# A change to a kernel

A Trainium2 kernel in raw Bass. Each change is traced through the code before it is run; then its result is given, and at the end why.

## The inputs

From the reference program:

~~~python
D_MODEL = 1024
BATCH = 1
SEQ = 256
DEPTH = 2
HEAD_DIM = 64
HEADS_A = 8
HEADS_B = 8
HEADS_C = 8
WIDTH = HEADS_A * HEAD_DIM
N_BRANCH = 3
ROPE_DIM = HEAD_DIM // 4
ROPE_THETA = 500000.0
MOBA_BLOCK = 256
MOBA_TOPK = 3
MOBA_Q_CHUNK = 32
IDX_HEADS = 8
IDX_DIM = 64
DSA_TOPK_MAX = 256
Q_BLOCK = 128
RMS_EPS = 1e-6
SECTION_SIZES = (
    WIDTH, WIDTH, WIDTH, WIDTH,
    WIDTH, WIDTH, WIDTH, WIDTH,
    WIDTH, WIDTH, WIDTH, WIDTH,
    IDX_HEADS * IDX_DIM, IDX_DIM, IDX_HEADS,
    HEADS_C,
    N_BRANCH * D_MODEL,
)
D_IN = sum(SECTION_SIZES)
SPLIT_POINTS = tuple(int(v) for v in np.cumsum(SECTION_SIZES)[:-1])
CTX_LEN = 256
GRID_W = 64
D_FF = 2816
N_MOD = 9
EPS = 1e-6
ROPE_BASE = 10000.0
MLA_HEADS = 8
MLA_NOPE = 64
MLA_ROPE = 32
MLA_V = 64
MLA_Q_LORA = 384
MLA_KV_LORA = 256
CONV_CH = 512
CONV_WIDTH = 31
GQA_HEADS = 8
GQA_KV_HEADS = 2
NA_HEADS = 8
WIN_H = 8
WIN_W = 16
EVEN_KV_COLS = MLA_KV_LORA + MLA_ROPE
EVEN_CONV_OFF = EVEN_KV_COLS + MLA_Q_LORA
def setup_inputs(seed=0):
    out = dict(first_inputs(seed))
    for name, value in second_inputs(seed + 1).items():
        if name != "x":
            out[name + "_2"] = value
    return out
def setup_inputs(seed=0):
    import zlib
    import numpy as np
    out = dict(_drawn_inputs(seed))
    spreads = {}
    factors = {'norm_gain': 3.953,
     'l0_mod_b_2': 3.499,
     'l0_ffn1_norm_2': 8.0,
     'l0_mix_norm_2': 8.0,
     'l0_mla_q_norm_2': 8.0,
     'l0_mla_w_uq_2': 3.094,
     'l0_mla_kv_norm_2': 8.0,
     'l0_mla_q_gain_2': 8.0,
     'l0_mla_k_gain_2': 8.0,
     'l0_conv_glu_b_2': 28.393,
     'l0_conv_dw_b_2': 27.893,
     'l0_conv_ln_g_2': 36.499,
     'l0_conv_ln_b_2': 41.616,
     'l0_ffn2_norm_2': 8.0,
     'l1_mod_b_2': 4.111,
     'l1_ffn1_norm_2': 8.0,
     'l1_mix_norm_2': 8.0,
     'l1_gqa_q_gain_2': 8.0,
     'l1_gqa_k_gain_2': 21.458,
     'l1_na_q_gain_2': 8.0,
     'l1_na_k_gain_2': 23.554,
     'l1_na_rpb_2': 64.0,
     'l1_ffn2_norm_2': 32.73}
    for name, (base, spread) in spreads.items():
        noise = np.random.default_rng([zlib.crc32(name.encode()), seed]).standard_normal(out[name].shape)
        drawn = base * np.exp(spread * noise) if base else spread * noise
        out[name] = __import__('jax').numpy.asarray(drawn.astype(out[name].dtype))
    for name, factor in factors.items():
        out[name] = (out[name] * factor).astype(out[name].dtype)
    return out
~~~

## The kernel

This version passes the check below. Parts that the changes do not touch are left out, as marked.

~~~python
from contextlib import ExitStack, contextmanager
import numpy as np
import concourse.bass as bass
from concourse import mybir
from concourse.alu_op_type import AluOpType as ALU
ACT = mybir.ActivationFunctionType
F32 = mybir.dt.float32
F32R = mybir.dt.float32r
BF16 = mybir.dt.bfloat16
AX_X = mybir.AxisListType.X
P = 128
D = 1024
KD = D // P
SEQ = 256
# ... lines 15 to 36 left out
BANKS = 8
ROTATING = 6
BANK = 512
PARTS = 4
LAG = 3
GROUPS = 4
# ... lines 43 to 86 left out
        for at, kind in ((0, "mean"), (1, "center"), (2, "square"), (3, "var"), (4, "invert"), (5, "scale")):
            out[at].append((kind, 0, 0))
        for i, at in enumerate((6, 7, 8, 9)):
            out[at].append(("tanh", 0, i))
        for i, at in enumerate((7, 8, 9, 10)):
            out[at].append(("gate", 0, i))
        for piece, at in enumerate((5, 6, 12, 13)):
# ... lines 94 to 98 left out
        for piece, at in enumerate((6, 7, 16, 17)):
# ... lines 100 to 107 left out
        for kind, l, _ in sum(fillers(nm), []):
# ... lines 109 to 152 left out
    at, out = 0, {}
# ... lines 154 to 161 left out
LATE, _ = columns([("rot_pair", P), ("cos64", 256), ("sin64", 256), ("cos32", 256), ("sin32", 256), ("window", 512)])
# ... lines 163 to 178 left out
    def __init__(self, before=None):
        self.before = before
        self.labels, self.strides, self.turns, self.banks = {}, {}, {}, {}
class Engine:
    def __init__(self, book, sems):
        self.book, self.sems = book, sems
# ... lines 185 to 187 left out
    def step(self, sem, label=None):
        n = self.count[sem.name] = self.count.get(sem.name, 0) + 1
        self.last = (sem.name, n, self.loop_name)
        for name in (label, self.next_label):
            if name is not None:
                assert name not in self.book.labels, name
                self.book.labels[name] = self.last
        self.next_label = None
        if self.loop_name is None:
            return n
        return self.turn * self.stride(self.loop_name, sem.name) + n
    def name_last(self, label):
        self.book.labels[label] = self.last
    def name_next(self, label):
        self.next_label = label
    def stride(self, loop, sem):
        return self.book.before.strides[loop, sem] if self.book.before else 1
    def at(self, label, shift=0, it=None):
        sem, n, loop = self.book.before.labels[label]
        if loop is None:
            return self.sems[sem], n
        stride = self.stride(loop, sem)
        if it is None and loop == self.loop_name:
            return self.sems[sem], self.turn * stride + (n + shift * stride)
        return self.sems[sem], n + (self.book.before.turns[loop] - 1 if it is None else it) * stride
    def new(self, label, shift=0, it=None):
        if self.book.before is None:
            return False
        sem, n, loop = self.book.before.labels[label]
        if self.loop_name is not None:
            return loop == self.loop_name or self.seen.get(sem, 0) < n
        value = self.at(label, shift, it)[1]
        if self.seen.get(sem, 0) >= value:
            return False
        self.seen[sem] = value
        return True
    @contextmanager
    def loop(self, engine, name, turns, first=0):
        before = dict(self.count)
# ... lines 227 to 230 left out
        self.book.turns[name] = turns
        for sem, n in self.count.items():
            stride = n - before.get(sem, 0)
            self.book.strides[name, sem] = stride
# ... lines 235 to 237 left out
def program(nc, book, weights, d_const, d_late, d_param, d_cond, d_x, d_ctx, d_bias, d_out):
# ... lines 239 to 250 left out
    with ExitStack() as ctx:
        def sb(name, shape):
            return ctx.enter_context(nc.sbuf_tensor(name, shape, F32))
# ... lines 254 to 275 left out
        rs = sb("rs", [P, BANK])
        stat = sb("stat", [P, 4, 12])
        cond = sb("cond", [P, 2, D])
        products = ctx.enter_context(nc.sbuf_tensor("products", [P, D], BF16))
# ... lines 280 to 283 left out
        psum = ctx.enter_context(nc.psum_tensor("psum", [P, BANKS, BANK], F32))
        sems = {n: ctx.enter_context(nc.semaphore(n)) for n in SEMAPHORES}
        (attended, combined, copied, exponentiated, piece_multiplied, gated,
         hidden_written, weights_rounded, weights_split, ffn_added, mixer_added, modulated, multiplied, normed,
         partnered, probs_ready, projected, rooted, roped, scales_prepared,
         shifted, squared, summed, tap_added, tap_multiplied, cleared, normalised) = sems.values()
# ... lines 290 to 300 left out
        def C(name):
            at, n = CONST[name] if name in CONST else (SHARED + LATE[name][0], LATE[name][1])
            return cst[:, at:at + n]
# ... lines 304 to 309 left out
            def take(self, *shape, area=0):
                n = int(np.prod(shape))
                v = slab[:, self.at[area]:self.at[area] + n]
                self.at[area] += n
                assert self.at[area] <= AREAS[area][1], (area, self.at)
                if len(shape) == 2:
                    v = v.rearrange("p (a b) -> p a b", a=shape[0])
                if len(shape) == 3:
                    v = v.rearrange("p (a b c) -> p a b c", a=shape[0], b=shape[1])
                return v
# ... lines 320 to 368 left out
        s2.at[0] = y_at
# ... lines 370 to 384 left out
        probs2 = slab[:, low_at:low_at + 6 * BANK].rearrange("p (a b) -> p a b", a=3)
        probsT2 = slab[:, y_at:y_at + 4 * BANK].rearrange("p (a b) -> p a b", a=2)
# ... lines 387 to 393 left out
        probs3 = s3.take(3, 2 * BANK)
        g_bias = s3.take(2 * HEADS, SEQ, area=1)
        probsT3 = s3.take(2, 2 * BANK, area=1)
# ... lines 397 to 473 left out
        NORM_N = {nm: SEQ if nm in ("b1.0", "b1.1", "b2.1.n2") else TOK for nm in BEFORE}
# ... lines 475 to 487 left out
        def head_norms(nm):
# ... lines 489 to 492 left out
            if nm == "b2.0.lora":
# ... lines 494 to 498 left out
                return pieces, [[2], [0, 1], [3, 4, 5]], C("lora_scale"), m_roots[:, 0, :]
            if nm == "b2.0.heads":
# ... lines 501 to 506 left out
                return pieces, [[4], [5], [0], [6], [1], [7], [2], [8], [3], [9]], C("heads_scale"), m_roots[:, 1, :]
# ... lines 508 to 517 left out
        def piece_number(nm, half, i=0):
            return piece_of[start[f"{nm}_first"][0]] + half * PIECES + i
        def tile_number(nm, half, t=0):
            return (2 * FFNS.index(nm) + half) * KH + t
        def piece_chunk(nm, half, i):
            if i < 2 * KH and half:
                return chunks_of[f"{nm}_in1"][i // 2]
            if i < 2 * KH:
                return chunks_of[f"{nm}_in0"][i // 2 - 2] if i >= PARTS else start[f"{nm}_{('first', 'second')[i // 2]}"][0]
# ... lines 527 to 558 left out
        def _(sp):
            E = Engine(book, sems)
# ... lines 561 to 564 left out
            for c, s in enumerate(stage_of):
# ... lines 566 to 568 left out
                base = k + sum(n for (s2_, n, _), a in zip(plan, np.cumsum([0] + [n for _, n, _ in plan])[:-1])
# ... lines 570 to 573 left out
                if c in ROTARY_AT:
                    l, m = ROTARY_AT[c]
                    copied_label, _, view = rotary_tile(l, m)
# ... lines 577 to 580 left out
                    else:
                        before = "partners.zero"
                    if E.new(before if before == "partners.zero" else before + "'"):
                        sp.wait_ge(*E.at(before if before == "partners.zero" else before + "'"))
# ... lines 585 to 598 left out
                for n in range(len(PE_CONV)):
                    if c == start["b2.0.taps"][0] + n:
# ... lines 601 to 603 left out
                        for j in range(4):
                            w = min(REACH, YW - j)
                            for g in range(GROUPS):
# ... lines 607 to 622 left out
        def _(pe):
            E = Engine(book, sems)
            state = dict(c=0, bank=0, o=0, rotating=BANKS)
            occupant = {}
            def take(label, rotating=None, fixed=None):
                rotating = rotating or state["rotating"]
                b = state["bank"] % rotating if fixed is None else fixed
                if fixed is None:
                    state["bank"] = (b + 1) % rotating
                if b in occupant:
                    if E.new(occupant[b] + "'"):
                        pe.wait_ge(*E.at(occupant[b] + "'"))
                occupant[b] = label
                book.banks[label] = b
                return psum[:, b, :]
# ... lines 638 to 644 left out
            def product(out, lhsT, rhs, k, n):
                return nc.tensor.matmul(out, lhsT, rhs, start=(k == 0), stop=(k == n - 1))
            def features(nm, c, w, cols, rhs, N, tiles, first=0, rotating=None):
                per = BANK // N
                wv = w[:, 0:len(rhs) * cols].rearrange("p (k n) -> p k n", n=cols)
                for t in range(tiles):
# ... lines 651 to 653 left out
                    for k, (r, lab) in enumerate(rhs):
# ... lines 655 to 657 left out
                        mm = product(acc[:, N * (t % per):N * (t % per) + N], wv[:, k, P * t:P * t + P], r, k, len(rhs))
# ... lines 659 to 663 left out
            def features3(nm, c, rhs, N, tiles, first=0, rotating=None, close=True):
                per = BANK // N
# ... lines 666 to 684 left out
            def first_features(names, rhs, N):
                per = BANK // N
# ... lines 687 to 730 left out
            def tokens3(nm, c, lhs, halves, toks, first=0, close=True):
                n = P * len(halves)
                per = BANK // n
                q = piece_of[c] + halves[0]
                lo = mixer_lo(c)
                pe.wait_ge(weights_split, piece_of[c] + halves[-1] + 1)
                for i, t in enumerate(toks):
# ... lines 738 to 743 left out
                    for k, (l_hi, l_lo, ready) in enumerate(lhs):
# ... lines 745 to 747 left out
                        hi = w_hi[:, q % PARTS:q % PARTS + len(halves), P * k:P * k + P]
                        nc.tensor.matmul(out2, l_hi[:, P * t:P * t + P], hi, start=(k == 0), stop=False)
                        mm = nc.tensor.matmul(out2, l_lo[:, P * t:P * t + P], hi, start=False, stop=False)
                        if last and k == len(lhs) - 1 and len(halves) == 2:
                            mm.then_inc(piece_multiplied, 1)
                            E.step(piece_multiplied)
                        mm = nc.tensor.matmul(out, l_hi[:, P * t:P * t + P], lo[:, k, P * halves[0]:P * halves[0] + n],
# ... lines 755 to 782 left out
            def tokens(nm, c, w, cols, a, b, lhs, ntok, first=0, close=True):
                n = b - a
                per = BANK // n
                wv = w[:, 0:len(lhs) * cols].rearrange("p (k n) -> p k n", n=cols)
                for t in range(ntok):
# ... lines 788 to 790 left out
                    for k, (r, lab) in enumerate(lhs):
# ... lines 792 to 794 left out
                        mm = product(acc[:, n * (t % per):n * (t % per) + n], r[:, P * t:P * t + P], wv[:, k, a:b], k, len(lhs))
# ... lines 796 to 802 left out
            def half_sums(acc, k, h, start=True, stop=True, at=0):
                per = SEQ // GROUPS
                for j in range(GROUPS):
                    off = SEQ * h + per * j
                    mm = nc.tensor.matmul(acc[GW * j:GW * j + GW, at:at + per], C("ones"), squares[:, k % 4, off:off + per],
                                          start=(k == 0 and start), stop=(k == KD - 1 and stop))
                return mm
            def norm_sums(nm, some):
                halves = NORM_N[nm] // SEQ
                if some[0] == 0:
                    state["sum"] = [take(f"{nm}.sum.{h}") for h in range(halves)]
                for k in some:
                    if E.new(f"{nm}.sq{k}"):
                        pe.wait_ge(*E.at(f"{nm}.sq{k}"))
                    for h in range(halves):
                        mm = half_sums(state["sum"][h], k, h)
                    mm.then_inc(summed, 1)
                    E.step(summed, f"{nm}.c{k}")
            def last_sums(nm, h):
                if E.new(f"{nm}.sq{KD - 1}.{h}"):
                    pe.wait_ge(*E.at(f"{nm}.sq{KD - 1}.{h}"))
                half_sums(state["sum"][h], KD - 1, h).then_inc(summed, 1)
                E.step(summed, f"{nm}.c{KD - 1}.{h}")
            def norm_banks(nm, sums):
                after = nm.replace(".n", ".ffn")
                if after in FFNS:
                    first = [(piece_number(after, 0) + i) % BANKS for i in (0, 1, 2, 3, 7)]
                else:
                    rotating = 7 if nm in ("b2.0.nm", "b2.1.nm") else state["rotating"]
                    first = [state["bank"] % rotating]
                    while len(first) < PARTS * NORM_N[nm] // BANK:
# ... lines 834 to 841 stand in the diff
                    mm = product(acc[:, SEQ * h + per * j:SEQ * h + per * j + per], row, rs[:, at:at + per], 0, 1)
                mm.then_inc(summed, 1)
                E.step(summed, label)
            def norm(nm, summed_before=0):
# ... lines 846 to 857 stand in the diff
                if E.new(f"context.sq{k}"):
                    pe.wait_ge(*E.at(f"context.sq{k}"))
                half_sums(state["context"], k, 0).then_inc(summed, 1)
                E.step(summed, f"context.c{k}")
                if k == KD - 1:
                    E.name_last("context.sum")
            def joint_sums(some):
                if some[0] == 0:
                    state["sum"] = take("joint.sum")
                for k in some:
                    if E.new(f"joint.sq{k}"):
                        pe.wait_ge(*E.at(f"joint.sq{k}"))
                    half_sums(state["sum"], k, 0, stop=False)
# ... lines 871 to 887 stand in the diff
                    pe.wait_ge(*E.at(ready))
                rows = view.shape[0]
                product(acc[0:rows, 0:N], C(mat)[0:rows, 0:rows], view, 0, 1).then_inc(partnered, 1)
                E.step(partnered, nm)
            def convolve(n, wv, chunk=None):
                acc = take(f"b2.0.conv.pe{n}", fixed=6).rearrange("p (a s) -> p a s", a=2)
                pe.wait_ge(s_shift[n], 16 * 4 * GROUPS)
                for k in range(QUADS):
                    for g in range(GROUPS):
                        mm = product(acc[GW * g:GW * g + GW, :, :], wv[:, n, k, GW * g:GW * g + GW], m_shifted[n][:, g, :, 4 * k:4 * k + SEQ],
                                     k, QUADS)
                if chunk is not None:
                    E.name_next(f"w{chunk}")
                mm.then_inc(tap_multiplied, 1)
                E.step(tap_multiplied, f"b2.0.conv.pe{n}")
            def attention(nm):
# ... lines 904 to 907 left out
                for t in range(n + 3):
                    if t < n:
# ... lines 910 to 914 left out
                        if u["kind"] == "fox":
                            for a, w in u["blocks"]:
                                for acc, lane in zip(accs, u["lanes"]):
                                    rows, hh = lane["rows"], lane["head"]
                                    at = rows.start + hh
                                    head = C("ident")[rows, at:at + 1].broadcast_to([HD, P])
                                    product(acc[:, a:a + w], head, csT[rows, 0:w], 0, 2)
                                for acc, lane in zip(accs, u["lanes"]):
                                    (lh, rh), = lane["mms"][u["blocks"].index((a, w))]
                                    mm = product(acc[:, a:a + w], lh, rh, 1, 2)
                        else:
                            for g, (a, w) in enumerate(u["blocks"]):
                                terms = len(u["lanes"][0]["mms"][g])
                                for k in range(terms):
                                    for acc, lane in zip(accs, u["lanes"]):
                                        lh, rh = lane["mms"][g][k]
                                        mm = product(acc[:, a:a + w], lh, rh, k, terms)
# ... lines 932 to 942 left out
                    if 2 <= t < n + 2:
                        v = t - 2
                        for i in range(2):
# ... lines 946 to 948 left out
                            for b in range(units[v]["width"] // P):
                                mm = nc.tensor.transpose(acc[:, P * b:P * b + P],
                                                         probs[:, v % 3, BANK * i + P * b:BANK * i + P * b + P], C("ident"))
                            mm.then_inc(attended, 1)
                            E.step(attended, f"{nm}.T{v}.{i}")
                    if t >= 3:
                        v = t - 3
                        u = units[v]
                        if u["first"]:
                            state["o"] ^= 1
                            state["acc"] = take(f"{nm}.O{v}", fixed=ROTATING + state["o"])
# ... lines 960 to 964 left out
                        for k, (vt, src, dst) in enumerate(u["av"]):
                            for i, lane in enumerate(u["lanes"]):
                                pT, oo = probsT[:, v % 2, BANK * i:BANK * i + BANK], acc[HD * i:HD * i + HD, dst]
# ... lines 968 to 972 left out
                                mm = product(oo, lane["v"][vt], pT, k, len(u["av"]))
                        mm.then_inc(attended, 1)
                        E.step(attended, state["ol"] if u["last"] else None)
            def quarter_sums(acc, stationary, moving, k, n):
                for j in range(GROUPS):
                    mm = product(acc[GW * j:GW * j + GW, 0:P], stationary, moving[:, P * j:P * j + P], k, n)
                return mm
            def spread_rows(out, roots, row, groups, quarters):
                n = P // groups
                for i, j in enumerate(quarters):
                    for g in range(groups):
                        a = GW * j + row + g
                        pick = C("ident")[:, a:a + 1].broadcast_to([P, n])
                        mm = product(out[n * g:n * g + n, P * i:P * i + P], pick, roots, 0, 1)
                return mm
            def conv_sums(what):
                acc = take(f"b2.0.conv.{what}", ROTATING - 1)
                for t in range(4):
# ... lines 991 to 993 left out
                    mm = quarter_sums(acc, C("ones"), m_yc[:, t, :] if what == "mean" else squares[:, t, :], t, 4)
                mm.then_inc(multiplied, 1)
                E.step(multiplied, f"b2.0.conv.{what}")
            def conv_spread(what):
# ... lines 998 to 1001 left out
                spread_rows(acc, m_roots[:, 2 if what == "center" else 3, :], 0, 1, range(GROUPS)).then_inc(multiplied, 1)
                E.step(multiplied, f"b2.0.conv.{what}")
            def ffn(nm, nn, N, then=None):
                q0 = piece_number(nm, 0)
                def vacated(i):
                    b = (q0 + i) % BANKS
# ... lines 1008 to 1010 left out
                def passes(q, i, k, n, rhs_hi, rhs_lo):
                    wh, wl = part_piece(w_hi, q, i), part_piece(w_lo, q, i)
                    acc = psum[:, q % BANKS, 0:N]
# ... lines 1014 to 1025 left out
                def first_pieces():
                    for k, i, part in first_passes(N):
# ... lines 1028 to 1031 left out
                        wh, wl, acc = part_piece(w_hi, q, i), part_piece(w_lo, q, i), psum[:, q % BANKS, 0:N]
# ... lines 1033 to 1045 left out
                for half in range(2):
# ... lines 1047 to 1049 left out
                    for i in range(0 if half else PARTS, 2 * KH):
                        m = tile + i // 2 - BANKS // 2
                        if i >= BANKS:
# ... lines 1053 to 1062 left out
                    for o in range(KD):
# ... lines 1064 to 1070 left out
                        if half and then and o in (5, 6):
                            if o == 5:
                                state["bank"] = piece_number(nm, 1, 2 * KH) % BANKS
                                for i in range(2):
                                    occupant[(state["bank"] + i) % BANKS] = f"{nm}_o1.{i}"
                            norm_sums(then, range(3) if o == 5 else range(3, 5))
                for o in range(2 * bool(then), KD):
                    q = piece_number(nm, 1, 2 * KH + o)
                    occupant[q % BANKS] = f"{nm}_o1.{o}"
                state["c"] = chunks_of[f"{nm}_out1"][-1] + 1
                E.count[piece_multiplied.name] = piece_number(nm, 1, PIECES)
            def sum_piece(nm, p):
                pieces = head_norms(nm)[0]
                H = pieces[p]
                if p == 0:
                    state["sums"] = take(f"{nm}.sum", fixed=7)
# ... lines 1087 to 1089 left out
                for row, off in H["parts"]:
                    at = GW - H["pick"] - row
                    for j in range(H["per"] // P):
                        over = [(q, r) for q, O in enumerate(pieces) for r, _ in O["parts"] if j < O["per"] // P]
                        mm = product(acc[GW * j:GW * j + GW, 0:P], C(f"pick{H['pick']}")[:, at:at + GW],
                                     squares[:, p % 4, off + P * j:off + P * j + P], over.index((p, row)), len(over))
                mm.then_inc(summed, 1)
                E.step(summed, f"{H['name']}.c")
                if p == len(pieces) - 1:
                    E.name_last(f"{nm}.sum")
            def spread_pieces(nm, i):
                pieces, spreads, _, roots = head_norms(nm)
                acc = take(f"{nm}.bc{i}")
                if E.new(f"{nm}.root"):
                    pe.wait_ge(*E.at(f"{nm}.root"))
                H = pieces[spreads[i][0]]
                for row, off in H["parts"]:
                    mm = spread_rows(acc[:, off:off + H["per"]], roots, row, H["pick"], range(H["per"] // P))
                mm.then_inc(summed, 1)
                E.step(summed, f"{nm}.bc{i}")
            def rotate_pieces(nm):
                for H in head_norms(nm)[0]:
# ... lines 1112 to 1117 stand in the diff
                norm(nm, 4 * l)
                rhs = normed(nm, SEQ)
                plain = [(h_plain[:, k, :], f"{nm}.t{k}") for k in range(KD)]
                def branch_projections(br, parts="qkvg"):
                    for part in parts:
                        for j in range(2):
                            if (br, part) == (0, "q"):
                                if j == 0:
                                    first_features([f"{nm}.q00.0", f"{nm}.q01.0"], rhs, SEQ)
                                continue
                            c, w = next_chunk()
                            if part == "v":
                                tokens3(f"{nm}.v{br}{j}", c, rhs, (0, 1), range(QT))
                            else:
# ... lines 1132 to 1146 left out
                for hh in range(HEADS):
# ... lines 1148 to 1153 left out
                    product(acc[:, 0:P], qiT[rows, hh // 2, 0:P], kiT[rows, 0:P], 0, 1)
                    mm = product(acc[:, P:CAUSAL], qiT[rows, hh // 2, P:SEQ], kiT[rows, :], 0, 1)
# ... lines 1156 to 1161 left out
                for t in range(QT):
                    product(acc[0:8, 0:SEQ], fz[:, t, 0:8], C("upto")[:, SEQ * t:SEQ * t + SEQ], t, QT)
                for t in range(QT):
                    product(acc[HD:HD + 8, 0:SEQ], fz[:, t, 0:8], C("upto")[:, SEQ * t:SEQ * t + SEQ], t, QT)
                for q in range(QT):
                    for t in range(QT):
                        mm = product(acc[:, SEQ + 8 * q:SEQ + 8 * q + 8],
                                     C("upto")[:, SEQ * t + P * q:SEQ * t + P * q + P], fz[:, t, 0:8], t, QT)
# ... lines 1170 to 1178 left out
                for j in range(4):
# ... lines 1180 to 1183 left out
                    if j == 3:
                        if l == 0:
                            norm_sums("b1.1", range(4))
                        else:
                            joint_sums(range(4))
# ... lines 1189 to 1218 left out
            def up_tile(label, view, wv, cols, rhs):
                acc = take(label)
                for k, (r, ready) in enumerate(rhs):
                    if E.new(ready):
                        pe.wait_ge(*E.at(ready))
                    mm = product(acc, wv[:, k, cols], r, k, len(rhs))
# ... lines 1225 to 1245 left out
            tokens("b2.0.mv", c, w, 1024, 512, 1024, [(r[:, P:TOK], None) for r, _ in kv], 3, first=1)
# ... lines 1247 to 1251 left out
            state["rotating"] = BANKS
# ... lines 1253 to 1292 left out
            state["rotating"] = BANKS
# ... lines 1294 to 1303 left out
        def _(act):
            E = Engine(book, sems)
            A = nc.scalar.activation
            def bank(label, N=BANK):
                if E.new(label):
                    act.wait_ge(*E.at(label))
                return psum[:, E.bank(label), 0:N]
            def norm(nm, ahead=None):
# ... lines 1312 to 1316 left out
                else:
                    A(warm[:, :], C("eps"), ACT.Sqrt).then_inc(rooted, 1)
# ... lines 1319 to 1340 left out
                per = SEQ // GROUPS
                for h in range(N // SEQ):
                    if E.new(f"{nm}.c{KD - 1}.{h}"):
                        act.wait_ge(*E.at(f"{nm}.c{KD - 1}.{h}"))
                    A(rs[:, per * h:per * h + per], psum[:, E.bank(f"{nm}.sum.{h}"), 0:per], ACT.Sqrt, scale=1.0 / D,
                      bias=C("eps")).then_inc(rooted, 1)
                    act.wait_ge(rooted, E.step(rooted, f"{nm}.sum.{h}'"))
# ... lines 1348 to 1360 left out
            def context_root():
                per = SEQ // GROUPS
                A(rs[:, per:2 * per], bank("context.sum", per), ACT.Sqrt, scale=1.0 / D, bias=C("eps")).then_inc(rooted, 1)
                act.wait_ge(rooted, E.step(rooted, "context.sum'"))
            def joint_norm(ahead):
                for k in range(KD):
# ... lines 1367 to 1371 left out
                    if k >= 4:
                        if E.new(f"joint.c{k - 4}"):
                            act.wait_ge(*E.at(f"joint.c{k - 4}"))
# ... lines 1375 to 1377 left out
                    act.wait_ge(rooted, E.step(rooted, f"joint.sq{k}"))
                if E.new("joint.both"):
                    act.wait_ge(*E.at("joint.both"))
                per = SEQ // GROUPS
                A(rs[:, 0:per], rs[:, 0:per], ACT.Sqrt, scale=1.0 / D, bias=C("eps2")).then_inc(rooted, 1)
                act.wait_ge(rooted, E.step(rooted, "joint.deviation"))
                A(rs[:, 2 * per:3 * per], psum[:, E.bank("joint.sum"), 0:per], ACT.Sqrt, scale=1.0 / D,
                  bias=C("eps")).then_inc(rooted, 1)
                act.wait_ge(rooted, E.step(rooted, "joint.sum'"))
# ... lines 1387 to 1430 left out
            def attention(nm):
# ... lines 1432 to 1434 left out
                for t in range(n + 3):
# ... lines 1436 to 1440 left out
                    if t < n:
                        u = units[t]
                        G = len(u["blocks"])
                        for i in range(2):
                            if E.new(f"{nm}.mx{t}.{i}"):
                                act.wait_ge(*E.at(f"{nm}.mx{t}.{i}"))
                            src = psum[:, E.bank(f"{nm}.S{t}.{i}"), :]
                            for g, (a, w) in enumerate(u["blocks"]):
                                at = G * i + g
                                A(probs[:, t % 3, BANK * i + a:BANK * i + a + w], src[:, a:a + w], ACT.Exp,
# ... lines 1451 to 1465 left out
                    if 2 <= t < n + 2:
                        v = t - 2
                        w = units[v]["width"]
                        for i in range(2):
                            A(probsT[:, v % 2, BANK * i:BANK * i + w], bank(f"{nm}.T{v}.{i}", w), ACT.Copy).then_inc(exponentiated, 1)
# ... lines 1471 to 1478 left out
            def ffn(nm, N):
                def gate(half, i):
# ... lines 1481 to 1486 left out
                    A(squares[:, m % 4, 0:N], psum[:, q % BANKS, 0:N], ACT.Silu).then_inc(gated, 1)
# ... lines 1488 to 1501 left out
            def root(nm):
                _, _, scale, roots = head_norms(nm)
                A(roots, bank(f"{nm}.sum", P), ACT.Sqrt, scale=scale, bias=C("eps")).then_inc(rooted, 1)
                act.wait_ge(rooted, E.step(rooted, f"{nm}.sum'"))
            def conv_norm(what):
# ... lines 1507 to 1515 left out
                if what == "var":
                    A(m_roots[:, 3, :], bank("b2.0.conv.var", P), ACT.Sqrt, scale=1.0 / 512, bias=C("eps")).then_inc(copied, 1)
                    act.wait_ge(copied, E.step(copied, "b2.0.conv.var'"))
            def early_exponential():
                A(warm[:, :], C("eps"), ACT.Exp).then_inc(copied, 1)
                act.wait_ge(copied, E.step(copied))
            if E.new("warm.zero"):
                act.wait_ge(*E.at("warm.zero"))
# ... lines 1524 to 1528 left out
            for l in range(2):
# ... lines 1530 to 1570 left out
                A(fz[:, 3, :], fz[:, 2, :], ACT.Ln, bias=C("one")).then_inc(copied, 1)
# ... lines 1572 to 1693 left out
            copy_values(0, 0)
            root("b2.1.heads")
            copy_values(0, 1)
            round_chunk(projections[8])
            early_exponential()
            for i in range(2):
                copy_values(1, i)
            attention("b2.1.att")
            for c in chunks_of["b2.1.out"][2:4]:
                round_chunk(c)
            norm("b2.1.n2", ffn_ahead("b2.1.ffn2"))
            modulate("b2.1.n2", 1, 2, SEQ, ffn_ahead("b2.1.ffn2"))
            ffn("b2.1.ffn2", SEQ)
        @block.gpsimd
        def _(pool):
# ... lines 1709 to 1714 stand in the diff
            if E.new("b2.0.ffn1_out.x7"):
                pool.wait_ge(*E.at("b2.0.ffn1_out.x7"))
            for n in range(len(PE_CONV)):
                nc.gpsimd.memset(m_shifted[n][3 * GW:P, :, :, REACH - 1:REACH], 0.0).then_inc(cleared, 1)
                E.step(cleared, "b2.0.conv.margin" if n else None)
            def normalise(nm):
                probs = PROBS[nm][0]
                for v, u in enumerate(ATT[nm]):
                    if E.new(f"{nm}.inverse{v}"):
                        pool.wait_ge(*E.at(f"{nm}.inverse{v}"))
                    G, st = len(u["blocks"]), stat[:, v % 4, :]
                    for i in range(2):
                        for g, (a, w) in enumerate(u["blocks"]):
                            pv, at = probs[:, v % 3, BANK * i + a:BANK * i + a + w], 8 + G * i + g
                            nc.gpsimd.tensor_scalar(pv, pv, st[:, at:at + 1], 1.0, ALU.mult, ALU.mult).then_inc(normalised, 1)
# ... lines 1730 to 1733 left out
        def _(dve):
            E = Engine(book, sems)
            V = nc.vector
            def bank(label, N=BANK):
                if E.new(label):
                    dve.wait_ge(*E.at(label))
                return psum[:, E.bank(label), 0:N]
            def norm(nm, gain=None, ahead=None, l=None, which=None):
# ... lines 1742 to 1745 left out
                per = SEQ // GROUPS
                for h in range(N // SEQ):
                    if E.new(f"{nm}.sum.{h}'"):
                        dve.wait_ge(*E.at(f"{nm}.sum.{h}'"))
                    V.reciprocal(rs[:, per * h:per * h + per], rs[:, per * h:per * h + per]).then_inc(normed, 1)
# ... lines 1751 to 1758 left out
            def joint_norm(nm, ahead):
                for i in range(2):
                    ahead(i)
                per = SEQ // GROUPS
                if E.new("context.sum'"):
                    dve.wait_ge(*E.at("context.sum'"))
                V.reciprocal(rs[:, per:2 * per], rs[:, per:2 * per]).then_inc(normed, 1)
                E.step(normed, "context.root")
                if E.new("joint.c7"):
                    dve.wait_ge(*E.at("joint.c7"))
                acc = psum[:, E.bank("joint.sum"), :]
                V.tensor_copy(rs[:, 0:per], acc[:, per:2 * per]).then_inc(normed, 1)
                dve.wait_ge(normed, E.step(normed))
                V.scalar_tensor_tensor(out=rs[:, 0:per], in0=acc[:, 0:per], scalar=EPS, in1=rs[:, 0:per],
                                       op0=ALU.mult, op1=ALU.add).then_inc(normed, 1)
                dve.wait_ge(normed, E.step(normed, "joint.both"))
                if E.new("joint.deviation"):
                    dve.wait_ge(*E.at("joint.deviation"))
                V.reciprocal(rs[:, 0:per], rs[:, 0:per]).then_inc(normed, 1)
                E.step(normed, "joint.root")
                if E.new("joint.sum'"):
                    dve.wait_ge(*E.at("joint.sum'"))
                V.reciprocal(rs[:, 2 * per:3 * per], rs[:, 2 * per:3 * per]).then_inc(normed, 1)
                E.step(normed, "final.root")
                scaled(nm, ahead, 0, 0, R("final"))
                if E.new("final.rs"):
                    dve.wait_ge(*E.at("final.rs"))
                scale = psum[:, E.bank("final.rs"), 0:SEQ]
                for k in range(KD):
                    V.scalar_tensor_tensor(out=x[:, k, 0:SEQ], in0=x[:, k, 0:SEQ], scalar=R("final", k, 1), in1=scale,
                                           op0=ALU.mult, op1=ALU.mult).then_inc(normed, 1)
                    dve.wait_ge(normed, E.step(normed, "final.rs'" if k == KD - 1 else None))
            def scaled_plain(nm, gain, ahead):
                if E.new(f"{nm}.rs.0"):
                    dve.wait_ge(*E.at(f"{nm}.rs.0"))
                scale = psum[:, E.bank(f"{nm}.rs.0"), 0:SEQ]
# ... lines 1795 to 1806 left out
                E.name_last(f"{nm}.rs.0'")
            def scaled(nm, ahead, l, which, final=None):
                N = NORM_N[nm]
                def times_root(k, h):
                    if E.new(f"{nm}.rs.{h}"):
                        dve.wait_ge(*E.at(f"{nm}.rs.{h}"))
                    scale = psum[:, E.bank(f"{nm}.rs.{h}"), half_of(h)]
# ... lines 1814 to 1822 left out
                    if k == KD - 1:
                        E.name_last(f"{nm}.rs.{h}'")
# ... lines 1825 to 1876 left out
            def modulations(n):
                for i in range(state["mod"], state["mod"] + n):
# ... lines 1879 to 1887 left out
                    V.tensor_tensor_reduce(out=products[:, :], in0=slot_of(c)[:, D * t:D * t + D], in1=cond[:, g, :], scale=1.0,
# ... lines 1889 to 1913 left out
            def attention(nm):
# ... lines 1915 to 1917 left out
                for t in range(n + 3):
                    if t < n:
# ... lines 1920 to 1924 left out
                        for i, lane in enumerate(u["lanes"]):
                            S = bank(f"{nm}.S{t}.{i}", u["width"])
                            if u["kind"] == "moba":
                                diagonal = S.rearrange("p (g k) -> p g k", k=P)[:, 0:3:2, :]
                                V.tensor_tensor(diagonal, diagonal, C("causal").rearrange("p (g k) -> p g k", k=P)[:, 0:3:2, :],
# ... lines 1930 to 1934 left out
                            if u["kind"] == "fox":
                                for g, (a, w) in enumerate(u["blocks"]):
                                    V.scalar_tensor_tensor(out=S[:, a:a + w], in0=S[:, a:a + w],
                                                           scalar=cq[:, g, lane["head"]:lane["head"] + 1],
                                                           in1=C("causal")[:, a:a + w], op0=ALU.add, op1=ALU.add).then_inc(probs_ready, 1)
# ... lines 1940 to 1950 left out
                    if 1 <= t <= n:
# ... lines 1952 to 1958 left out
                        for i in range(2 if nm.startswith("b1") else 0):
                            for g, (a, w) in enumerate(u["blocks"]):
                                pv, at = probs[:, v % 3, BANK * i + a:BANK * i + a + w], 8 + G * i + g
# ... lines 1962 to 1966 left out
                    for kind, _, c in fill[t]:
# ... lines 1968 to 2012 left out
            def ffn(nm, l, N, which, ahead=None):
                def hidden(half, i):
# ... lines 2015 to 2021 left out
                    V.tensor_tensor(s_m, s_m, psum[:, q % BANKS, 0:N], ALU.mult).then_inc(hidden_written, 1)
# ... lines 2023 to 2026 left out
                def add(half, o):
                    q = piece_number(nm, half, 2 * KH + o)
                    dve.wait_ge(piece_multiplied, q + 1)
                    for g in range(N // SEQ):
                        xv = x[:, o, SEQ * g:SEQ * g + SEQ]
                        V.scalar_tensor_tensor(out=xv, in0=psum[:, q % BANKS, SEQ * g:SEQ * g + SEQ], scalar=mscale[:, o, g:g + 1],
# ... lines 2033 to 2063 left out
            def invert(nm):
                roots = head_norms(nm)[3]
                if E.new(f"{nm}.sum'"):
                    dve.wait_ge(*E.at(f"{nm}.sum'"))
                V.reciprocal(roots, roots).then_inc(normed, 1)
# ... lines 2069 to 2077 left out
            def rope_pieces(nm):
                for H in head_norms(nm)[0]:
                    if H["rope"]:
                        cos, sin, N = H["rope"]
                        rope(nm, H["view"][:, 0:N], C(cos), C(sin), f"{H['name']}.r", N)
# ... lines 2083 to 2109 left out
            for l in range(2):
# ... lines 2111 to 2113 left out
                def rope_tile(m):
                    _, lab, view = rotary_tile(l, m)
                    dve.wait_ge(s_partner[m % 2], 64 * (4 * l + m // 2 + 1))
                    V.tensor_tensor(partner[:, m % 2, :], partner[:, m % 2, :], C("sin_part"), ALU.mult).then_inc(roped, 1)
                    dve.wait_ge(roped, E.step(roped))
                    V.tensor_tensor(view, view, C("cos_part"), ALU.mult).then_inc(roped, 1)
# ... lines 2120 to 2131 left out
                def rope_index(j):
                    rope(nm, flat(qiT[:, 2 * j:2 * j + 2, :]), C("cos_part"), C("sin_part"), f"{nm}.rqi{j}", 512)
# ... lines 2134 to 2149 left out
                rope(nm, kiT, C("cos_part")[:, 0:SEQ], C("sin_part")[:, 0:SEQ], f"{nm}.rki", SEQ)
# ... lines 2151 to 2177 left out
                V.tensor_tensor(isc, isc, C("causal"), ALU.add).then_inc(combined, 1)
# ... lines 2179 to 2322 left out
            for i in range(2 * HEADS):
                q = i % 2
                V.tensor_tensor(g_bias[:, i, :], g_bias[:, i, :], C("window")[:, SEQ * q:SEQ * q + SEQ], ALU.add).then_inc(combined, 1)
# ... lines 2326 to 2455 left out
    for n, (_, w_) in PARAM.items():
# ... lines 2457 to 2469 left out
def kernel(**inputs):
# ... lines 2471 to 2475 left out
    book = None
    for _ in range(2):
        nc = bacc.Bacc("TRN2", target_bir_lowering=False, num_devices=1)
        book = Book(book)
# ... lines 2480 to 2483 left out
~~~

## The check

Each version is built for the chip and then run in the instruction-level simulator with its race detector on. The run must end, and the outputs must be finite and agree with the reference within bounds. A version can fail by a data race, a semaphore race, a deadlock, NaN or inf, wrong values, a read of memory that it has not written, or a refusal by the build. The simulator fills memory that was never written with NaN and refuses most reads of bytes that still belong to an earlier tile.

## Change 1, to the kernel above

~~~diff
--- before.py
+++ after.py
@@ -834,8 +834,11 @@
                         first.append((first[-1] + 1) % rotating)
                 free = [b for b in range(BANKS) if b not in first and b not in sums] + [b for b in sums if b not in first]
                 return free[0:2]
-            def spread_half(label, bank, roots, h, at):
-                acc = take(label, fixed=bank)
+            def repeat(n, bank, at=SEQ):
+                for _ in range(n):
+                    product(psum[:, bank, at:at + P], C("ident"), C("ident"), 0, 1)
+            def spread_half(label, bank, roots, h, at, taken=False):
+                acc = psum[:, bank, :] if taken else take(label, fixed=bank)
                 per = SEQ // GROUPS
                 for j in range(GROUPS):
                     row = C("ident")[:, GW * j:GW * j + 1].broadcast_to([P, P])
@@ -846,12 +849,18 @@
                 halves = NORM_N[nm] // SEQ
                 norm_sums(nm, range(summed_before, KD - 1))
                 banks = norm_banks(nm, [book.banks[f"{nm}.sum.{h}"] for h in range(halves)])
+                take(f"{nm}.rs.0", fixed=banks[0])
+                repeat(4, banks[0])
                 for h in range(halves):
                     last_sums(nm, h)
+                repeat(4 if halves == 2 else 9, banks[0])
                 for h in range(halves):
                     if E.new(f"{nm}.root.{h}"):
                         pe.wait_ge(*E.at(f"{nm}.root.{h}"))
-                    spread_half(f"{nm}.rs.{h}", banks[h], rs, h, SEQ // GROUPS * h)
+                    spread_half(f"{nm}.rs.{h}", banks[h], rs, h, SEQ // GROUPS * h, taken=h == 0)
+                read = [b for b in (book.banks[f"{nm}.sum.{h}"] for h in range(halves)) if b not in banks[0:halves]]
+                if read:
+                    repeat(6, read[0], 0)
             def context_sums(k):
                 if k == 0:
                     state["context"] = take("context.sum")
@@ -871,17 +880,22 @@
                     half_sums(state["sum"], k, 1, start=False, at=SEQ // GROUPS).then_inc(summed, 1)
                     E.step(summed, f"joint.c{k}")
             def joint_norm(nm):
-                joint_sums(range(4, KD))
+                joint_sums(range(4, KD - 1))
                 banks = norm_banks(nm, [book.banks["joint.sum"]])
                 if E.new("context.root"):
                     pe.wait_ge(*E.at("context.root"))
                 spread_half(f"{nm}.rs.1", banks[1], rs, 1, SEQ // GROUPS)
+                take(f"{nm}.rs.0", fixed=banks[0])
+                repeat(3, banks[0])
+                joint_sums(range(KD - 1, KD))
+                repeat(6, banks[0])
                 if E.new("joint.root"):
                     pe.wait_ge(*E.at("joint.root"))
-                spread_half(f"{nm}.rs.0", banks[0], rs, 0, 0)
+                spread_half(f"{nm}.rs.0", banks[0], rs, 0, 0, taken=True)
                 if E.new("final.root"):
                     pe.wait_ge(*E.at("final.root"))
                 spread_half("final.rs", (piece_number("b2.0.ffn1", 0) + 7) % BANKS, rs, 0, 2 * SEQ // GROUPS)
+                repeat(4, book.banks["joint.sum"], 0)
             def rotate(nm, view, mat, ready, N):
                 acc = take(nm)
                 if E.new(ready):
@@ -1112,6 +1126,10 @@
                     if H["rope"]:
                         N = H["rope"][2]
                         rotate(f"{H['name']}.r", H["view"][:, 0:N], "rot_pair", f"{H['name']}.n", N)
+            if E.new("products.zero"):
+                pe.wait_ge(*E.at("products.zero"))
+            for _ in range(14):
+                product(psum[:, BANKS - 1, :], products[:, 0:P], products[:, 0:BANK], 0, 1)
             pe.wait_ge(s_first, 32)
             for l in range(2):
                 nm = f"b1.{l}"
@@ -1709,6 +1727,8 @@
             E = Engine(book, sems)
             nc.gpsimd.memset(warm[:, :], 0.0).then_inc(cleared, 1)
             E.step(cleared, "warm.zero")
+            nc.gpsimd.memset(products[:, 0:BANK], 0.0).then_inc(cleared, 1)
+            E.step(cleared, "products.zero")
             nc.gpsimd.memset(flat(partner), 0.0).then_inc(cleared, 1)
             E.step(cleared, "partners.zero")
             pool.wait_ge(s_first, 32)
~~~

### Trace

1. The hunks, in order.
 - Hunk 1 adds `repeat(n, bank, at=SEQ)`: matmuls of `C("ident")` by itself into `psum[:, bank, at:at + P]`, with no increment. `spread_half` gains `taken`, which skips `take`.
 - Hunk 2 changes `norm`. `take(f"{nm}.rs.0", fixed=banks[0])` moves ahead of `last_sums`. Repeats of 4, then 4 or 9, go into `banks[0]` columns 256 to 383, and 6 go into columns 0 to 127 of a sum bank after the spreads.
 - Hunk 3 changes `joint_norm`. Sum k = 7 moves behind the `rs.1` spread, 3 and 6 repeats go into `banks[0]`, and 4 go into the `joint.sum` bank at column 0.
 - Hunk 4 adds 14 bf16 matmuls from `products` into bank 7 before `pe.wait_ge(s_first, 32)`.
 - Hunk 5 adds a gpsimd memset of `products[:, 0:BANK]`, one more increment of `cleared`.

2. Operands. In `repeat`, lhsT is [128, 128] fp32, rhs is [128, 128], and the output has 128 fp32 columns. 256 + 128 = 384 is below 512, so it stays in one bank. The warm-up takes `products[:, 0:P]` as [128, 128] bf16 and `products[:, 0:BANK]` as [128, 512] bf16, and writes 512 fp32 columns, exactly one 2 KiB bank. `products` is `[P, D]` bf16 with D = 1024, so 0:512 is inside. The memset covers all that is read. GpSimd writes SBUF only, which is allowed. These operands close as legal.

3. Do the `repeat` matmuls clear bits of an accumulation that is still open? They carry start=True, and the Trainium skill's page "PSUM — Partial Sum Buffer" says `first_mm` clears the bits of the whole bank for the quadrants written. The first 4 come before `last_sums`, while `sum.h` is still open with k = 7 missing. So `banks[0]` must not be a sum bank.
 - FFN case: `first` has 5 banks. For q0 = 0 it is {0, 1, 2, 3, 7}, leaving 4, 5, 6. At most two are sums, so `free[0]` is a non-sum bank, since `free` lists those first. This holds for any q0, as 8 - 5 - 2 = 1.
 - Non-FFN case with N = 256: PARTS * 256 / 512 = 2 banks in `first` and one sum, leaving 5.
 - Non-FFN case with N = 512 (the `TOK` value consistent with `half_of` and two halves): 4 in `first` and two sums, leaving 2.
 `banks[0]` is never a sum bank, so this closes on `b not in sums` being listed first.

4. First trip by hand, `b1.0`, if nothing was taken earlier: `sum.0` takes bank 0, `state["bank"]` is 1, `first` = [1, 2], `banks` = [3, 4]. The repeats write bank 3 columns 256 to 383, and the spread writes columns 0 to 255 with `h=0`. Then `read` = [0] and 6 repeats write bank 0. The spread has its own start=True product per column group, so cleared bits do no harm.

5. Is anyone still reading `banks[0]` when the early repeats write it? `take` waits for `occupant[b] + "'"` before returning, and every repeat follows it. DVE readers of `rs.0` wait for the label `f"{nm}.rs.0"`, which `E.step(summed, label)` sets in the spread, after all `banks[0]` repeats. The later 6 go to another bank. The Trainium skill's page on TensorE says MATMULs start and complete in program order, so the spread's increment covers the earlier repeats. No bank conflict follows here.

6. Could the early `take` deadlock against `last_sums`? The occupant's release would have to depend on `c7`. After an FFN the worst occupant is an output piece such as `o1.7`. Its release is the DVE `add`, which updates `x[:, 7]` and so must precede square 7, the input of `last_sums`. Other occupants belong to earlier phases. The current `sum.h'` does depend on `c7`, but step 3 excludes those banks. This closes.

7. The 6 repeats after the spreads in `norm`: is the sum bank still being read? ACT reads `sum.h` in `A(rs..., ACT.Sqrt)` and posts `sum.h'`. DVE waits for that, applies the reciprocal, and `root.h` follows. PE waits for every `root.h` before `if read:`. Both reads are therefore finished. With two halves, `banks[1]` may be a sum bank and then holds `rs.1`; the filter `not in banks[0:halves]` excludes it. `occupant` keeps the old sum label, already satisfied, and the next writer is the same PE queue. This closes.

8. `joint_norm`: has the order become circular? PE now waits for `context.root` and the `rs.1` bank before posting `joint.c7`. DVE posts `context.root` after waiting for `context.sum'` and before waiting for `joint.c7`. ACT must post `context.sum'` before its wait for `joint.both`, since DVE produces `joint.both` after `context.root`. ACT's square 7 waits for `joint.c3`, not for `joint.c7`. No cycle through `joint.c7` appears in the printed lines. The body of `ahead(i)` is left out.

9. `joint_norm` banks: `first` holds 5 and the one sum is excluded, so at least two others remain (8 - 5 - 1 = 2). Neither `banks[0]` nor `banks[1]` is `joint.sum`. The 3 and 6 repeats surround sum 7 without touching its bank. The two half sums of k = 7 keep start=False on the second, so the group stays as before. This closes.

10. The last 4 repeats write `book.banks["joint.sum"]` columns 0 to 127. Its readers are the DVE copy and combine, then the ACT Sqrt that posts `joint.sum'`. `final.root` follows both and PE waits for it, so reads are done. Could that bank equal `(piece_number("b2.0.ffn1", 0) + 7) % BANKS`, where `final.rs` was just spread? Equality would overwrite `final.rs` and collide with DVE's read, and no filter stands here as in `norm`. `state["bank"]` at the joint take and `piece_of` come from left-out lines, so equality is neither shown nor excluded. It remains a risk.

11. Warm-up into bank 7: no `take`, no reader, and nothing before it on PE. Any later use of bank 7 is written by PE first with start, in order. The read of `products` waits for `products.zero`, value 2 of `cleared`. Pool is the only source of `cleared` in the printed lines, in its queue. `partners.zero` becomes 3, and sp reaches it through `E.at`, so the count follows the book. No numeric wait on `cleared` is printed.

12. Write after read on `products`: DVE writes `out=products[:, :]` in `modulations`. Does anything order this after the pool memset and the 14 PE reads? If DVE has earlier waited for a PE label such as `b1.0.rs.0`, then yes: that increment follows the warm-up in PE order, and PE had waited for the memset. The first `modulations` call and its waits (1879 to 1887) are left out. Its inputs are a weight chunk and `cond`; the first chunks serve the `b1.0` projections, and the DVE norm waits for `rs.0`. Without waits of its own that order it, a call before that norm would race, but none is printed.

13. Is `C("ident")` loaded at the first repeat? PE passes `pe.wait_ge(s_first, 32)` before any norm, and the sums there already read `C("ones")` from the same `cst` tensor. The split of its loads is left out, and nothing printed puts `ident` in a later load.

14. Weighing. The riskiest new access is the repeat before the last sums, closed by `free` listing non-sum banks first. Two points rest on unseen numbers: the `joint.sum` bank against `final.rs`, and the first `modulations` against the warm-up reads. No printed line leads to a fault, and the bank choice and ordering look consistent. The forecast is a pass, with a data race as the main alternative.

Verdict before the run: it passes the check (chance of passing: 72 in 100).

### Result

The version passed the check. It also gave the right result on a Trainium2 chip.

## Why change 1 passed

A near version failed with a data race:

~~~text
PsumBankConflict: PSUM bank conflict (core 0): DVE READ(psum) and the earlier PE WRITE(psum) both use PSUM bank 6, partitions 0-31, and nothing orders them: the earlier instruction is PE instruction #8032 and engine DVE is only synchronized with PE instructions through #8026.
Prior Instruction I-9965 :  PE Matmult out=[dt.float32@psum_set+3072:[[4096, 128], [1, 128]]] in=[dt.float32@cst_set:[[2398, 128], [1, 128]], dt.float32@cst_set:[[2398, 128], [1, 128]]] start_tensor_calc=True stop_tensor_calc=True tile_size=(128, 128) tile_position=(0, 0) 
[cut]
~~~

From that version to this one:

~~~diff
--- before.py
+++ after.py
@@ -859,5 +859,7 @@
                         pe.wait_ge(*E.at(f"{nm}.root.{h}"))
                     spread_half(f"{nm}.rs.{h}", banks[h], rs, h, SEQ // GROUPS * h, taken=h == 0)
-                repeat(6, book.banks[f"{nm}.sum.0"], 0)
+                read = [b for b in (book.banks[f"{nm}.sum.{h}"] for h in range(halves)) if b not in banks[0:halves]]
+                if read:
+                    repeat(6, read[0], 0)
             def context_sums(k):
                 if k == 0:
~~~

The place most likely to break is the last block of `norm`: six matmuls that nobody waits for, issued after the spreads. When a two-half norm precedes an FFN, `first` holds 5 banks. If both sum banks lie outside them, 8 - 5 - 2 = 1 non-sum bank is left. `free` then continues with `[b for b in sums if b not in first]`, so `banks[1]` is the bank of `sum.0`, and `rs.1` is spread into it. DVE reads it through `psum[:, E.bank(f"{nm}.rs.{h}"), half_of(h)]`.

The near version wrote `repeat(6, book.banks[f"{nm}.sum.0"], 0)` regardless. Its message shows this: `psum_set+3072` is 6 x 512, bank 6, with `cst_set` for both operands and a [128, 128] output. DVE is ordered only through #8026, and #8032 is 6 further on, which likely is the last repeat, with #8026 the spread that carries the increment. The label DVE was reading is not printed; `rs.1` is likely.

Here `if b not in banks[0:halves]` drops that bank and leaves `sum.1`. ACT's Sqrt on that bank precedes `root.1`, for which PE has waited. The rule is in the message and in the PSUM page of the Trainium skill: two engines must be ordered by bank and quadrant, not by address.

The trace in hindsight. Step 7 decided it: `banks[1]` may be a sum bank holding `rs.1`, and the filter excludes it. Step 14 ranked the early repeats into `banks[0]` as the riskiest, while the near run points to the late six; both are closed by printed lines. Step 10's doubt, the `joint.sum` bank against `final.rs`, had no printed line to close it. The pass under the race detector settles it for this build, as does step 12's doubt about `modulations` writing `products` after the warm-up reads. Steps 8, 12 and 13 rested partly on left-out lines.

To carry over. When filler matmuls without an increment are added after a result, check in every norm shape that their bank is not one that now holds a result another engine still reads, including a sum bank that was reused for it.
